# A change to a kernel

A Trainium2 kernel in Tile. Each change is traced through the code before it is run; then its result is given, and at the end why.

## The inputs

From the reference program:

~~~python
D_MODEL = 1024
BATCH = 1
SEQ = 128
DEPTH = 1
DEC_BATCH = 1
DEC_SEQ = 1024
PAST_LEN = 256
GRID_W = 64
N_HEADS_A = 4
HEAD_K = 128
HEAD_V = 128
D_A = N_HEADS_A * HEAD_V
CONV_K = 5
CHUNK = 64
N_GROUPS_B = 4
POOL_WINDOWS = (2, 4, 8, 16)
D_B = 512
GROUP_B = D_B // N_GROUPS_B
D_FF = 2816
N_MOD = 6
EPS = 1e-6
D_IN = 4 * D_A + 4 * N_HEADS_A + D_B + 2 * D_MODEL
kernel_name = "hybrid_deltanet_pool_diffusion_step"
_drawn_inputs = setup_inputs
def setup_inputs(seed: int = 0) -> dict:
    key = jax.random.key(seed)
    ks = jax.random.split(key, 24)
    f32 = jnp.float32
    def nrm(k, shape, scale):
        return jax.random.normal(k, shape, f32) * scale
    dt = jnp.exp(jax.random.uniform(ks[14], (DEPTH, 2, N_HEADS_A), f32, math.log(1e-3), math.log(1e-1)))
    return {
        'x_prompt': nrm(ks[0], (BATCH, SEQ, D_MODEL), 1.0),
        'x_sample': nrm(ks[1], (DEC_BATCH, DEC_SEQ, D_MODEL), 1.0),
        'state_delta': nrm(ks[2], (DEC_BATCH, DEPTH, 2, N_HEADS_A, HEAD_K, HEAD_V), HEAD_K ** -0.5),
        'c': nrm(ks[3], (DEC_BATCH, D_MODEL), 1.0),
        'c_ctx': nrm(ks[4], (D_MODEL,), 1.0),
        'w_mod': nrm(ks[5], (DEPTH, D_MODEL, N_MOD * D_MODEL), 0.5 * D_MODEL ** -0.5),
        'b_mod': nrm(ks[6], (DEPTH, N_MOD * D_MODEL), 0.01),
        'g_pre_mix': 1.0 + nrm(ks[7], (DEPTH, D_MODEL), 0.02),
        'g_post_mix': 1.0 + nrm(ks[8], (DEPTH, D_MODEL), 0.02),
        'g_pre_ffn': 1.0 + nrm(ks[9], (DEPTH, D_MODEL), 0.02),
        'g_post_ffn': 1.0 + nrm(ks[10], (DEPTH, D_MODEL), 0.02),
        'w_in': nrm(ks[11], (DEPTH, D_MODEL, D_IN), D_MODEL ** -0.5),
        'conv_w': nrm(ks[12], (DEPTH, CONV_K, 3 * D_A), CONV_K ** -0.5),
        'a_log': jnp.log(jax.random.uniform(ks[13], (DEPTH, 2, N_HEADS_A), f32, 1.0, 16.0)),
        'dt_bias': dt + jnp.log(-jnp.expm1(-dt)),
        'g_onorm': 1.0 + nrm(ks[15], (DEPTH, HEAD_V), 0.02),
        'w_a_proj': nrm(ks[16], (DEPTH, D_A, D_MODEL), D_A ** -0.5),
        'w_pool': nrm(ks[17], (DEPTH, N_GROUPS_B, GROUP_B, GROUP_B), GROUP_B ** -0.5),
        'pool_scale': 1.0 + nrm(ks[18], (DEPTH, D_B), 0.02),
        'w_b_proj': nrm(ks[19], (DEPTH, D_B, D_MODEL), D_B ** -0.5),
        'w_o': nrm(ks[20], (DEPTH, D_MODEL, D_MODEL), D_MODEL ** -0.5),
        'w_up': nrm(ks[21], (DEPTH, D_MODEL, 2 * D_FF), D_MODEL ** -0.5),
        'w_down': nrm(ks[22], (DEPTH, D_FF, D_MODEL), D_FF ** -0.5),
    }
def setup_inputs(seed=0):
    import zlib
    import numpy as np
    out = dict(_drawn_inputs(seed))
    spreads = {}
    factors = {'state_delta': 5.954,
     'b_mod': 2.935,
     'g_post_mix': 8.0,
     'g_pre_ffn': 22.248,
     'g_post_ffn': 32.565,
     'g_onorm': 37.376,
     'pool_scale': 25.844}
    for name, (base, spread) in spreads.items():
        noise = np.random.default_rng([zlib.crc32(name.encode()), seed]).standard_normal(out[name].shape)
        drawn = base * np.exp(spread * noise) if base else spread * noise
        out[name] = __import__('jax').numpy.asarray(drawn.astype(out[name].dtype))
    for name, factor in factors.items():
        out[name] = (out[name] * factor).astype(out[name].dtype)
    return out
~~~

## The kernel

This version passes the check below. Parts that the changes do not touch are left out, as marked.

~~~python
from collections import deque
from contextlib import ExitStack
import numpy as np
import concourse.bass as bass
import concourse.tile as tile
from concourse import mybir
from concourse._compat import with_exitstack
F32 = mybir.dt.float32
F32R = mybir.dt.float32r
AF = mybir.ActivationFunctionType
ALU = mybir.AluOpType
PSUM = bass.MemoryType.PSUM
DRAM = bass.MemoryType.DRAM
P = 128
D = 1024
T_CTX = 128
T_LAT = 1024
T = T_CTX + T_LAT
NT = T // P
CH = 384
NCH = T // CH
H = 4
NFF = 22
GRID_W = 64
GRID_H = T_LAT // GRID_W
WINDOWS = (2, 4, 8, 16)
SL = 1160
EPS = 1e-6
SCALE = 128.0 ** -0.5
F_TR, F_GK, F_D1, F_SUB, F_D2, F_M, F_S1, F_S2, F_S3 = 500, 500, 5500, 850, 5500, 1000, 300, 600, 400
OFF_QKV, OFF_Z, OFF_AB, OFF_U, OFF_GA, OFF_GB = 0, 1536, 2048, 2064, 2576, 3600
C_ID, C_SU, C_SL, C_NU, C_NL, C_SEL = [P * i for i in range(6)]
NCONST = C_SEL + 2
C_U, C_L, C_ONE = 0, P, 2 * P
def tokpos(t):
    return t if t < T_CTX else t + 2
# ... lines 37 to 46 left out
    sums = np.concatenate([u, lo, np.ones((P, P), np.float32)], axis=1)
    rc = np.zeros((4, T), np.float32)
    def counts(n, w):
        t = np.arange(n)
        return np.clip(t + w - w // 2, 0, n) - np.clip(t - w // 2, 0, n)
# ... lines 52 to 62 left out
def hybrid_layer(ctx: ExitStack, tc: tile.TileContext, ins, outs, dbg=None):
    nc = tc.nc
    PE, DVE, ACT, POOL, SP = nc.tensor, nc.vector, nc.scalar, nc.gpsimd, nc.sync
    I = ins
    y_ctx, y_lat, new_state = outs
    const = ctx.enter_context(tc.tile_pool(name="const", bufs=1))
    slots = ctx.enter_context(tc.tile_pool(name="slots", bufs=33))
    wts = ctx.enter_context(tc.tile_pool(name="wts", bufs=2))
    tmp = ctx.enter_context(tc.tile_pool(name="tmp", bufs=4))
    ps = ctx.enter_context(tc.tile_pool(name="ps", bufs=3, space=PSUM))
    dram = ctx.enter_context(tc.tile_pool(name="dram", bufs=1, space=DRAM))
    uid = [0]
    def slot(dtype=F32, name="s"):
        uid[0] += 1
        return slots.tile([P, SL], dtype, tag="s", name=f"{name}{uid[0]}")
    def small(shape, tag, bufs=4, dtype=F32):
        uid[0] += 1
        return tmp.tile(shape, dtype, tag=tag, bufs=bufs, name=f"{tag}{uid[0]}")
    def psd(name="d"):
        uid[0] += 1
        return ps.tile([P, 512], F32, tag="d", bufs=5, name=f"{name}{uid[0]}")
    def psg(name="g"):
        uid[0] += 1
        return ps.tile([P, 512], F32, tag="g", bufs=3, name=f"{name}{uid[0]}")
    def v3(ap, a, b, o=0):
        return ap[:, o:o + a * b].rearrange("p (a b) -> p a b", b=b)
    def bc_mid(ap, n):
        return ap.rearrange("p (o n) -> p o n", o=1).to_broadcast([ap.shape[0], n, ap.shape[1]])
    def bc_last(ap, n):
        return ap.rearrange("p (n o) -> p n o", o=1).to_broadcast([ap.shape[0], ap.shape[1], n])
# ... lines 93 to 96 left out
    def w_load():
# ... lines 98 to 102 left out
        t = wts.tile([P, 1024], F32, tag="raw", bufs=2, name=f"wraw{i}")
# ... lines 104 to 109 left out
        SP.dma_start(out=v, in_=src)
        wraw[i] = (t, n)
    def w_split():
# ... lines 113 to 119 left out
        hi = wts.tile([P, 1024], F32R, tag="hi", bufs=2, name=f"whi{i}")
        lo = wts.tile([P, 1024], F32R, tag="lo", bufs=2, name=f"wlo{i}")
# ... lines 122 to 124 left out
    def w_get():
        i = wstate["used"]
        while wstate["split"] <= i:
            w_split()
        wstate["used"] += 1
        return wsplit.pop(i)
    def w_ahead():
        while wstate["split"] <= wstate["used"] and wstate["split"] < len(wq):
            w_split()
        while wstate["raw"] < wstate["split"] + 2 and wstate["raw"] < len(wq):
            w_load()
    def split(src, hi, lo):
        ACT.activation(out=hi, in_=src, func=AF.Copy)
        DVE.tensor_tensor(out=lo, in0=src, in1=hi.bitcast(F32), op=ALU.subtract)
# ... lines 139 to 158 left out
        DVE.reciprocal(out=r, in_=s)
        DVE.tensor_tensor(out=a, in0=r, in1=r, op=ALU.mult)
        DVE.tensor_tensor(out=a, in0=a, in1=x, op=ALU.mult)
        DVE.tensor_scalar(out=a, in0=a, scalar1=-0.5, scalar2=1.5, op0=ALU.mult, op1=ALU.add)
        DVE.tensor_tensor(out=y, in0=r, in1=a, op=ALU.mult)
# ... lines 164 to 168 left out
    def rstd_cols(ss, n):
        x = small([P, 16], "rsx", 2)[:, 0:n]
        DVE.tensor_scalar(out=x, in0=ss, scalar1=1.0 / D, scalar2=EPS, op0=ALU.mult, op1=ALU.add)
        return sqrt_cols(x, n, True)
    def sumsq(src, acc):
        j = slot(name="junk")
        n = src.shape[-1]
        ACT.activation(out=j[:, 0:n], in_=src, func=AF.Square, accum_out=acc)
    def dump(name, src):
        if dbg is not None and name in dbg:
            SP.dma_start(out=dbg[name], in_=src)
    with tc.manual_schedule():
        cst = const.tile([P, NCONST], F32, name="cst")
        ident = cst[:, C_ID:C_ID + P]
        SP.dma_start(out=cst, in_=I["consts"])
        vrs = slot(name="vrow")
        vrow, crw, crow, csil = vrs[:, 0:P], vrs[0:60, P:2 * P], vrs[0:16, 2 * P:3 * P], vrs[0:16, 3 * P:4 * P]
        SP.dma_start(out=crow[0:8], in_=I["c_ctx"].rearrange("(k p) -> k p", p=P))
        SP.dma_start(out=crow[8:16], in_=I["c"][0].rearrange("(k p) -> k p", p=P))
        r = 0
        vpos = {}
        def vload(name, src):
            nonlocal r
            n = src.shape[0]
            SP.dma_start(out=vrow[r:r + n], in_=src)
            vpos[name] = r
            r += n
        mod_src = I["w_mod"][0]
        def mod_load(v, n):
            tiles = []
            for kp in range(4):
                t = slot(name="wm")
                c0 = v * D + n * 512
                SP.dma_start(out=t[:, 0:D].rearrange("p (k n) -> p k n", k=2),
                             in_=mod_src[2 * kp * P:(2 * kp + 2) * P, c0:c0 + 512].rearrange("(k p) n -> p k n", p=P))
                tiles.append(t)
            return tiles
        def x_src(t):
            return I["x_prompt"][0] if t == 0 else I["x_sample"][0][(t - 1) * P:t * P]
        def x_load(c):
            out = []
            for t in range(3 * c, 3 * c + 3):
                x = slot(name="x")
                SP.dma_start(out=x[:, 0:D], in_=x_src(t))
                out.append(x)
            return out
        wm_t = []
        def wm_load():
            s, v, kk = len(wm_t) // 4, 1 - len(wm_t) // 2 % 2, len(wm_t) % 2
            t = slot(name="wm")
            c0 = v * D + s * 256
            SP.dma_start(out=t[:, 0:D].rearrange("p (k n) -> p k n", k=4),
                         in_=mod_src[kk * 512:(kk + 1) * 512, c0:c0 + 256].rearrange("(k p) n -> p k n", p=P))
            wm_t.append(t)
        xt = [x_load(0), x_load(1)]
        for _ in range(4):
# ... lines 225 to 231 left out
        SP.dma_start(out=crw, in_=I["conv_w"][0].rearrange("t (m p) -> (t m) p", p=P))
# ... lines 233 to 238 left out
        def wcol(src, off, nk, n=P):
            wq.append((src[:, :, off:off + n], (P, nk, n)))
        GORD = (3, 2, 1, 0)
        gates = [(kind, m) for m in range(8) for kind in "ba"]
        GATES = (gates[0:3], gates[3:6], gates[6:10], gates[10:16])
# ... lines 244 to 264 left out
        PH = 2
        NPH = NFF // PH
# ... lines 267 to 276 left out
        for _ in range(3):
# ... lines 278 to 282 left out
        cT = const.tile([P, 8, 32], F32, name="cT")
        POOL.memset(cT, 0.0)
        DVE.tensor_copy(out=cT[:, :, 0:2], in_=pt[:, 0:16].rearrange("p (c k) -> p k c", c=2))
        vcol = const.tile([P, nvec], F32, name="vcol")
        ccol = const.tile([P, 60], F32, name="ccol")
        sc1b = const.tile([P, 8], F32, name="sc1b")
        def vectors():
            pt = psd("vt")
            PE.transpose(pt[:, 0:nvec], vrow[0:nvec], ident[0:nvec, 0:nvec])
            ACT.copy(out=vcol, in_=pt[:, 0:nvec])
            PE.transpose(pt[:, P:P + 60], crw, ident[0:60, 0:60])
            ACT.copy(out=ccol, in_=pt[:, P:P + 60])
            b = vpos["b_mod"] + 8
            DVE.tensor_scalar(out=sc1b, in0=vcol[:, b:b + 8], scalar1=1.0, scalar2=None, op0=ALU.add)
        pad = [const.tile([P, 1158], F32, name=f"pad{i}") for i in range(2)]
# ... lines 298 to 302 left out
        def vc(name, i):
            return vcol[:, vpos[name] + i:vpos[name] + i + 1]
        def mod_half(part, n, tiles):
            if True:
                pm = psd("mod")
                for k in range(8):
                    g = 32 * (k % 4)
                    PE.matmul(pm[g:g + 32, :], cT[:, k, :], tiles[k // 2][:, (k % 2) * 512:(k % 2 + 1) * 512],
                              start=(k < 4), stop=(k >= 4), tile_position=(0, g))
                DVE.tensor_copy(out=part[:, n * 512:(n + 1) * 512], in_=pm)
        def mod_cols(v, part, out):
            pm = psd("modc")
            for k in range(8):
                PE.matmul(pm[:, 2 * k:2 * k + 2], part[:, k * P:(k + 1) * P], cst[:, C_SEL:C_SEL + 2],
                          start=True, stop=True)
            b = vcol[:, vpos["b_mod"] + 8 * v:vpos["b_mod"] + 8 * v + 8]
            DVE.tensor_tensor(out=out, in0=pm[:, 0:16].rearrange("p (k c) -> p c k", c=2),
                              in1=bc_mid(b, 2), op=ALU.add)
        grow_d = dram.tile([4, D], F32, name="grow_d")
        def mod_rows(v, part, g_name, slot_i):
            ga, gb = slot(name="gra")[0:2, 0:D], slot(name="grb")[0:2, 0:D]
            SP.dma_start(out=ga, in_=I["b_mod"][0:1, v * D:(v + 1) * D].to_broadcast([2, D]))
            SP.dma_start(out=gb, in_=I[g_name].to_broadcast([2, D]))
            for n in range(2):
                pm = psd("modr")
                PE.matmul(pm[0:2, :], cst[:, C_SEL:C_SEL + 2], part[:, n * 512:(n + 1) * 512], start=True, stop=True)
                cs = slice(n * 512, (n + 1) * 512)
                DVE.tensor_tensor(out=ga[:, cs], in0=pm[0:2, :], in1=ga[:, cs], op=ALU.add)
                DVE.tensor_tensor(out=ga[:, cs], in0=ga[:, cs], in1=gb[:, cs], op=ALU.mult)
            SP.dma_start(out=grow_d[2 * slot_i:2 * slot_i + 2, :], in_=ga)
        A1 = const.tile([P, 2, 8], F32, name="A1")
        B1 = const.tile([P, 2, 8], F32, name="B1")
        A2 = const.tile([P, 2, 8], F32, name="A2")
        B2 = const.tile([P, 2, 8], F32, name="B2")
        def make_A(A, gname):
            g = vcol[:, vpos[gname]:vpos[gname] + 8]
            DVE.tensor_scalar(out=A, in0=A, scalar1=1.0, scalar2=None, op0=ALU.add)
            DVE.tensor_tensor(out=A, in0=A, in1=bc_mid(g, 2), op=ALU.mult)
        stat = const.tile([P, 6, 16], F32, name="stat")
        def x_norm(c):
            for i in range(3):
                sumsq(xt[c][i][:, 0:D], stat[:, 0, 3 * c + i:3 * c + i + 1])
            rs = rstd_cols(stat[:, 0, 3 * c:3 * c + 3], 3)
            for i in range(3):
                DVE.tensor_scalar(out=xt[c][i][:, 0:D], in0=xt[c][i][:, 0:D], scalar1=rs[:, i:i + 1], scalar2=None,
                                  op0=ALU.mult)
# ... lines 349 to 374 left out
        def norm_tile(c, xs, A, B, k, hi, lo):
            pt = psd("xT")
            for i in range(3):
                PE.transpose(pt[:, i * P:(i + 1) * P], xs[i][:, k * P:(k + 1) * P], ident)
            for a, b, cond in ([(0, P, 0), (P, CH, 1)] if c == 0 else [(0, CH, 1)]):
                split_scaled(pt[:, a:b], A[:, cond, k:k + 1], B[:, cond, k:k + 1], hi[:, a:b], lo[:, a:b])
        def norm_steps(c, xs, A, B, dst):
            for k in range(8):
                norm_tile(c, xs, A, B, k, *dst(k))
                yield
        bg = deque()
        def flush_bg():
            while bg:
                bg.popleft()()
        def gemm(nk, act, evac, m=P, w=None, chunks=range(NCH)):
            hi, lo = w or w_get()
            for c in chunks:
                pt = psg()
                o = pt[0:m, 0:CH]
                for k in range(nk):
                    a_hi, a_lo = act(k, c)
                    wh, wl = hi[:, k * m:(k + 1) * m], lo[:, k * m:(k + 1) * m]
                    PE.matmul(o, wh, a_hi, start=(k == 0), stop=False)
                    PE.matmul(o, wh, a_lo, start=False, stop=False)
                    PE.matmul(o, wl, a_hi, start=False, stop=(k == nk - 1))
                    if c == 0 and k == 1 and w is None:
                        w_ahead()
                    if bg:
                        bg.popleft()()
                    yield 490
                evac(c, o)
        def h_at(k, c):
            return h_hi[k][:, c * CH:(c + 1) * CH], h_lo[k][:, c * CH:(c + 1) * CH]
        def conv_task(dst, m):
            pb = pad[pad_i[0] % 2]
            pad_i[0] += 1
            def evac(c, o):
                if c == 0:
                    ACT.copy(out=pb[:, 2:130], in_=o[:, 0:128])
                    ACT.copy(out=pb[:, 132:388], in_=o[:, 128:384])
                else:
                    ACT.copy(out=pb[:, 4 + c * CH:4 + (c + 1) * CH], in_=o)
            yield from gemm(8, h_at, evac)
            w = [ccol[:, t * 12 + m:t * 12 + m + 1] for t in range(5)]
            n = 1154
            ACT.activation(out=dst[:, 0:n], in_=pb[:, 0:n], func=AF.Copy, scale=w[0])
            def tap(t):
                DVE.scalar_tensor_tensor(out=dst[:, 0:n], in0=pb[:, t:t + n], scalar=w[t], in1=dst[:, 0:n],
                                         op0=ALU.mult, op1=ALU.add)
            def tap_pool(t):
                x = slot(name="tap")
                POOL.tensor_scalar(out=x[:, 0:n], in0=pb[:, t:t + n], scalar1=w[t], scalar2=None, op0=ALU.mult)
                POOL.tensor_tensor(out=dst[:, 0:n], in0=dst[:, 0:n], in1=x[:, 0:n], op=ALU.add)
            for t in range(1, 5):
                bg.append(lambda t=t: (tap_pool if m < 4 and m else tap)(t))
            bg.append(lambda: silus.append(dst) if m < 4 and m else
                      ACT.activation(out=dst[:, 0:n], in_=dst[:, 0:n], func=AF.Silu))
        silus = []
        def silu_pending():
            while silus:
                t = silus.pop()
                ACT.activation(out=t[:, 0:1154], in_=t[:, 0:1154], func=AF.Silu)
# ... lines 437 to 453 left out
        def pool_group(g, u, eng, queue):
            w = WINDOWS[g]
            p = w // 2
            def q(f, **kw):
                queue.append(lambda: getattr(eng, f)(**kw))
            rcb = slot(name="rc")
            s = slot(name="plS")
            t0 = slot(name="plA")
            t1 = slot(name="plB")
            SP.dma_start(out=rcb[:, 0:T], in_=I["rc"][g:g + 1].to_broadcast([P, T]))
            def pads(v, lo, hi):
                queue.append(lambda: eng.memset(lo, 0.0))
                queue.append(lambda: eng.memset(hi, 0.0))
            pads(t0, t0[:, 0:p], t0[:, p + T_CTX:p + T_CTX + p])
            q("tensor_copy", out=t0[:, p:p + T_CTX], in_=u[:, 0:T_CTX])
            window_sum(q, t0, t1, T_CTX, w, lambda t, a, b: t[:, a:b], s[:, 0:T_CTX])
            LW = GRID_W + w
            for half in range(2):
                nr = GRID_H // 2
                a0 = T_CTX + half * nr * GRID_W
                va, vb = v3(t0, nr, LW), v3(t1, nr, LW)
                pads(va, va[:, :, 0:p], va[:, :, p + GRID_W:LW])
                q("tensor_copy", out=va[:, :, p:p + GRID_W], in_=v3(u, nr, GRID_W, a0))
                window_sum(q, va, vb, GRID_W, w, lambda t, a, b: t[:, :, a:b], v3(s, nr, GRID_W, a0))
            LH = GRID_H + w
            grid = v3(s, GRID_H, GRID_W, T_CTX)
            for half in range(2):
                ncol = GRID_W // 2
                va, vb = v3(t0, LH, ncol), v3(t1, LH, ncol)
                cs = slice(half * ncol, (half + 1) * ncol)
                pads(va, va[:, 0:p], va[:, p + GRID_H:LH])
                q("tensor_copy", out=va[:, p:p + GRID_H, :], in_=grid[:, :, cs])
                window_sum(q, va, vb, GRID_H, w, lambda t, a, b: t[:, a:b, :], grid[:, :, cs])
            q("tensor_tensor", out=s[:, 0:T], in0=s[:, 0:T], in1=rcb[:, 0:T], op=ALU.mult)
            q("tensor_tensor", out=s[:, 0:T], in0=s[:, 0:T], in1=u[:, 0:T], op=ALU.subtract)
            d_raw[g] = s
            if eng is DVE:
                queue.append(lambda: pool_split(g))
        def pool_split(g):
            s = d_raw.pop(g)
            hi, lo = slot(F32R, "dh"), slot(F32R, "dl")
            split(s[:, 0:T], hi[:, 0:T], lo[:, 0:T])
            d_act[g] = (hi, lo)
        def u_task(g, early=None):
            u = slot(name="u")
            def evac(c, o):
                ACT.copy(out=u[:, c * CH:(c + 1) * CH], in_=o)
            if early is None:
                yield from gemm(8, h_at, evac)
            else:
                w, acc = early
                for c, o in enumerate(acc):
                    evac(c, o)
                w_ahead()
                if len(acc) < NCH:
                    yield from gemm(8, h_at, evac, w=w, chunks=range(len(acc), NCH))
            if g == 3:
                now = deque()
                pool_group(g, u, POOL, now)
                while now:
                    now.popleft()()
            else:
                pool_group(g, u, DVE, bg)
        abt = []
        def ab_task():
            abt.append(slot(name="ab"))
            abs_ = abt[0][0:16]
            def evac(c, o):
                ACT.copy(out=abs_[:, c * CH:(c + 1) * CH], in_=o)
            yield from gemm(8, h_at, evac, m=16)
        gcol = {}
        gc_d = dram.tile([72, P], F32, name="gc_d")
        def gate_prep(fill):
            pt = psd("abT")
            abs_ = abt.pop()[0:16]
            for c in range(NT):
                PE.transpose(pt[:, c * 16:(c + 1) * 16], abs_[:, c * P:(c + 1) * P], ident[0:16, 0:16])
            dtb = const.tile([P, 8], F32, name="dtb")
            alg = const.tile([P, 8], F32, name="alg")
            SP.dma_start(out=dtb, in_=I["dt_bias"].rearrange("o d h -> o (d h)").to_broadcast([P, 8]))
            SP.dma_start(out=alg, in_=I["a_log"].rearrange("o d h -> o (d h)").to_broadcast([P, 8]))
            ab = pt[:, 0:144].rearrange("p (c j) -> p j c", j=16)
            def col(name):
                t = const.tile([P, 72], F32, name=name)
                gcol[name] = t
                return t
            def w3(t):
                return t.rearrange("p (j c) -> p j c", c=NT)
            xa, ax, e, s2, q, t1 = (slot(name="gp") for _ in range(6))
            xa, ax, e, s2, q, t1 = (t[:, 0:72] for t in (xa, ax, e, s2, q, t1))
            beta = col("beta")
            fill(1500)
            DVE.tensor_tensor(out=w3(xa), in0=ab[:, 0:8, :], in1=bc_last(dtb, NT), op=ALU.add)
            ACT.activation(out=w3(beta), in_=ab[:, 8:16, :], func=AF.Sigmoid)
            DVE.scalar_tensor_tensor(out=ax, in0=xa, scalar=-1.0, in1=xa, op0=ALU.mult, op1=ALU.max)
            ACT.activation(out=e, in_=ax, func=AF.Exp, scale=-1.0)
            DVE.tensor_scalar(out=t1, in0=e, scalar1=2.0, scalar2=None, op0=ALU.add)
            DVE.reciprocal(out=q, in_=t1)
            DVE.tensor_tensor(out=t1, in0=q, in1=e, op=ALU.mult)
            DVE.tensor_tensor(out=s2, in0=t1, in1=t1, op=ALU.mult)
            n_terms = 9
            DVE.tensor_scalar(out=q, in0=s2, scalar1=1.0 / (2 * n_terms + 1), scalar2=None, op0=ALU.mult)
            for i in range(n_terms - 1, 0, -1):
                DVE.scalar_tensor_tensor(out=q, in0=q, scalar=1.0 / (2 * i + 1), in1=s2, op0=ALU.add, op1=ALU.mult)
            DVE.scalar_tensor_tensor(out=q, in0=q, scalar=1.0, in1=t1, op0=ALU.add, op1=ALU.mult)
            DVE.tensor_scalar(out=xa, in0=xa, scalar1=0.0, scalar2=None, op0=ALU.max)
            DVE.scalar_tensor_tensor(out=q, in0=q, scalar=2.0, in1=xa, op0=ALU.mult, op1=ALU.add)
            ACT.activation(out=alg, in_=alg, func=AF.Exp)
            DVE.tensor_scalar(out=alg, in0=alg, scalar1=-1.0, scalar2=None, op0=ALU.mult)
            DVE.tensor_tensor(out=w3(q), in0=w3(q), in1=bc_last(alg, NT), op=ALU.mult)
            fill(4000)
            pc = psd("gc")
            sums = slot(name="sums")
            SP.dma_start(out=sums[:, 0:3 * P], in_=I["sums"])
            PE.matmul(pc[:, 0:36], sums[:, C_U:C_U + P], q[:, 0:36], start=True, stop=True)
            PE.matmul(pc[:, 36:72], sums[:, C_L:C_L + P], q[:, 36:72], start=True, stop=True)
            PE.matmul(pc[:, 72:144], sums[:, C_ONE:C_ONE + P], q, start=True, stop=True)
            gc = col("gc")
            DVE.tensor_copy(out=gc, in_=pc[:, 0:72])
            DVE.tensor_tensor(out=t1, in0=pc[:, 72:144], in1=gc, op=ALU.subtract)
            ACT.activation(out=col("egc"), in_=gc, func=AF.Exp)
            ACT.activation(out=col("edl"), in_=t1, func=AF.Exp)
            ACT.activation(out=col("egl"), in_=pc[:, 72:144], func=AF.Exp)
            DVE.tensor_scalar(out=col("negc"), in0=gcol["egc"], scalar1=-1.0, scalar2=None, op0=ALU.mult)
            fill(1500)
            pr = psd("gcT")
            PE.transpose(pr[0:72, 0:P], gc, ident)
            gr = slot(name="gr")
            DVE.tensor_copy(out=gr[0:72, 0:P], in_=pr[0:72, 0:P])
            SP.dma_start(out=gc_d, in_=gr[0:72, 0:P])
        ya_hi, ya_lo = [None] * 4, [None] * 4
        def ya_load(k):
            s = slot(name="yr")
            SP.dma_start(out=s[:, 0:T], in_=ya_d[k])
            ya_hi[k], ya_lo[k] = slot(F32R, "yah"), slot(F32R, "yal")
            bg.append(lambda: split(s[:, 0:T], ya_hi[k][:, 0:T], ya_lo[k][:, 0:T]))
        sw_d = dram.tile([2, NT, 4, 32, 32], F32, name="sw_d")
        sx_d = dram.tile([2, NT, 4, 32, 32], F32, name="sx_d")
        ya_d = dram.tile([H, P, T], F32, name="ya_d")
        mb_d = dram.tile([8, P, T], F32, name="mb_d")
        sg_d = dram.tile([8, P, T], F32, name="sg_d")
        xn_d = dram.tile([T, D], F32, name="xn_d")
        D_next = {}
        def decay(h):
            out = []
            for d in range(2):
                t = slot(name="D")
                o = (d * 4 + h) * NT
                SP.dma_start(
                    out=v3(t, NT, P),
                    in_=gc_d[o:o + NT].rearrange("(o c) n -> o c n", o=1).to_broadcast([P, NT, P]),
                )
                cm = C_NU if d == 0 else C_NL
                POOL.tensor_tensor(out=v3(t, NT, P), in0=v3(t, NT, P), in1=bc_last(gcol["gc"][:, o:o + NT], P),
                                   op=ALU.subtract)
                POOL.tensor_tensor(out=v3(t, NT, P), in0=v3(t, NT, P), in1=bc_mid(cst[:, cm:cm + P], NT), op=ALU.add)
                out.append(t)
            D_next[h] = out
        def decay_exp(h, d):
            t = D_next[h][d]
            ACT.activation(out=t[:, 0:T], in_=t[:, 0:T], func=AF.Exp)
        def delta_head(h, qC, kC, vC, fill, prev_final):
            def tk(t, c):
                o = tokpos(c * P)
                return t[:, o:o + P]
            def gcs(name, d, c=None):
                o = (d * 4 + h) * NT
                return gcol[name][:, o:o + NT] if c is None else gcol[name][:, o + c:o + c + 1]
# ... lines 622 to 625 left out
            IN = D_next[h]
# ... lines 627 to 629 left out
            for c in range(NT):
# ... lines 631 to 639 left out
                ACT.activation(out=j2, in_=pt[:, 2 * P:3 * P], func=AF.Square, accum_out=ssq[:, c:c + 1])
                fill(F_TR)
            if h == 0:
                for d in range(2):
# ... lines 644 to 661 left out
            W = [slot(name="W") for _ in range(2)]
            for c in range(NT):
                pt = psd("gk")
                PE.matmul(pt[:, 0:P], tk(kC, c), tk(kC, c), start=True, stop=True)
                PE.matmul(pt[:, P:2 * P], tk(kC, c), tk(qC, c), start=True, stop=True)
                fill(F_GK)
                cs = slice(c * P, (c + 1) * P)
                for d in range(2):
# ... lines 670 to 674 left out
            WD = slot(name="WD")
# ... lines 676 to 682 left out
            WB, XB = slot(name="WB"), slot(name="XB")
# ... lines 684 to 688 left out
            POOL.tensor_tensor(out=v3(vT, NT, P), in0=v3(vT, NT, P), in1=bc_last(nk, P), op=ALU.mult)
            next(prev_final, None)
            fill(F_D1)
            wb = WB[0:72, 0:1024].rearrange("p (r s) -> p r s", s=32)
            xb = XB[0:72, 0:1024].rearrange("p (r c) -> p r c", c=32)
            tt = WD
            for s in range(31):
# ... lines 696 to 699 left out
                DVE.tensor_tensor(out=xb[:, s + 1:32, 0:m], in0=xb[:, s + 1:32, 0:m], in1=o, op=ALU.add)
                fill(F_SUB)
            SP.dma_start(out=sx_d.rearrange("d c b r s -> (d c b) (r s)"), in_=XB[0:72, 0:1024])
            X = [slot(name="X") for _ in range(2)]
# ... lines 704 to 707 left out
            XT = v3(XT64, NT, 64)
            POOL.memset(XT64[:, 0:NT * 64], 0.0)
            XS = slot(name="XS")
            XDv = [v3(XS, NT, 32, d * NT * 32) for d in range(2)]
            XTbv, QTv = v3(XS, NT, 32, 2 * NT * 32), v3(XS, NT, 32, 3 * NT * 32)
            next(prev_final, None)
            for d in range(2):
                SP.dma_start(out=XDv[d], in_=sx_d[d].rearrange("c b r s -> (b r) c s"))
# ... lines 716 to 718 left out
            for b in range(2):
                bs = slice(32 * b, 32 * b + 32)
                SP.dma_start(out=XT[bs, :, bs], in_=sx_d[0, :, b].rearrange("c r s -> r c s"))
            fill(F_D2)
            DVE.transpose(out=XTbv, in_=XDv[1])
            for b in range(4):
                bs = slice(32 * b, 32 * b + 32)
                DVE.transpose(out=Xv[0][bs, :, bs], in_=XDv[0][bs])
            for b in range(2):
                bs = slice(32 * b, 32 * b + 32)
                b2 = slice(64 + 32 * b, 96 + 32 * b)
                ACT.copy(out=XT[b2, :, bs], in_=XTbv[b2])
            fill(1000)
            l1a = psd("l1a")
            lv = v3(l1a, NT, 32)
            for c in range(NT):
                for p_, q_ in ((0, 1), (2, 3)):
# ... lines 736 to 738 left out
                    PE.matmul(lv[qq, c], Wv[0][pp, c, qq], XDv[0][pp, c], start=True, stop=True,
                              tile_position=(32 * p_, 32 * q_))
            fill(500)
            DVE.tensor_copy(out=QTv, in_=lv)
            fill(600)
# ... lines 744 to 767 left out
            for c0, c1 in parts:
# ... lines 769 to 774 left out
                DVE.tensor_copy(out=Q2v[:, c0:c1], in_=l2[:, 0:c1 - c0])
                fill(800)
            for c0, c1 in parts:
                l2 = v3(psd("l2b"), 8, 64)
# ... lines 779 to 784 left out
                DVE.tensor_copy(out=Xv[0][lo_, c0:c1, hi_], in_=l2[lo_, 0:c1 - c0])
                fill(800)
            if h == 0:
                for d in range(2):
# ... lines 789 to 798 left out
            S = [None, None]
# ... lines 800 to 802 left out
            sso = small([P, 16], "sso", 2)
            late = []
            def late_o():
                while late:
                    late.pop(0)()
            def update_o(d, c, p4, p5):
                o = oa[:, c * P:(c + 1) * P]
# ... lines 810 to 824 left out
            def step(cf, cb):
# ... lines 826 to 828 left out
                def half(t, d):
                    return t[:, d * P:(d + 1) * P]
                p4 = None
                if not first:
# ... lines 833 to 840 left out
                    for d in range(2):
                        PE.matmul(half(p4, d), tk(qC, cc[d]), S[d], start=True, stop=True)
                    fill(F_S1)
                else:
                    r = [vT[:, 0:P]] * 2
# ... lines 846 to 856 left out
                for d in range(2):
                    c = cc[d]
                    v1[d] = small([P, P], "v1", 3)
                    ACT.activation(out=v1[d], in_=half(p2, d), func=AF.Copy, scale=bp[d][:, c:c + 1])
                fill(F_S2)
                if not last:
                    p3 = psd("p3")
# ... lines 864 to 880 left out
                for d in range(2):
                    late.append(lambda d=d, c=cc[d], a=half(p4, d) if p4 is not None else None, b=half(p5, d):
                                update_o(d, c, a, b))
                fill(F_S3)
            step(0, 0)
            if h + 1 < H:
# ... lines 887 to 898 left out
            def final():
# ... lines 900 to 910 left out
                for c in range(NCH):
# ... lines 912 to 917 left out
                    if h == H - 1:
                        cs = slice(c * CH, (c + 1) * CH)
                        split(ya[:, cs], ya_hi[h][:, cs], ya_lo[h][:, cs])
                    fill(500)
                if h < H - 1:
                    SP.dma_start(out=ya_d[h], in_=ya[:, 0:T])
                dump(f"ya{h}", ya[:, 0:T])
            return final()
        def run(g):
            for _ in g:
                pass
        qkvC = {}
        zC = {}
        def qkv_tasks(h):
            ts = [slot(name="qkv") for _ in range(3)]
            qkvC[h] = ts
            for j in range(3):
                yield from conv_task(ts[j], j * 4 + h)
        def z_task(h):
            z = slot(name="z")
            zC[h] = z
            def evac(c, o):
                ACT.activation(out=z[:, c * CH:(c + 1) * CH], in_=o, func=AF.Silu)
            yield from gemm(8, h_at, evac)
        def pool_proj():
            while len(d_act) < 3:
                bg.popleft()()
            hi, lo = w_get()
            w_ahead()
            pool_split(3)
            for g in (2, 1, 0, 3):
                yh, yl = slot(F32R, "ybh"), slot(F32R, "ybl")
                yb_hi[g], yb_lo[g] = yh, yl
                dh, dl = d_act.pop(g)
                for c in range(NCH):
                    cs = slice(c * CH, (c + 1) * CH)
                    pt = psg()
                    wh, wl = hi[:, g * P:(g + 1) * P], lo[:, g * P:(g + 1) * P]
                    PE.matmul(pt[:, 0:CH], wh, dh[:, cs], start=True, stop=False)
                    PE.matmul(pt[:, 0:CH], wh, dl[:, cs], start=False, stop=False)
                    PE.matmul(pt[:, 0:CH], wl, dh[:, cs], start=False, stop=True)
                    split_scaled(pt[:, 0:CH], vc("pool_scale", g), None, yh[:, cs], yl[:, cs])
                    yield 490
        def yb_at(k, c):
            return yb_hi[k][:, c * CH:(c + 1) * CH], yb_lo[k][:, c * CH:(c + 1) * CH]
        def yb_task(m):
            t = slot(name="sg")
            def evac(c, o):
                ACT.copy(out=t[:, c * CH:(c + 1) * CH], in_=o)
            yield from gemm(4, yb_at, evac)
            SP.dma_start(out=mb_d[m], in_=t[:, 0:T])
        def gb_task(m):
            t = slot(name="sg")
            SP.dma_start(out=t[:, 0:T], in_=mb_d[m])
            def evac(c, o):
                cs = slice(c * CH, (c + 1) * CH)
                ACT.activation(out=o, in_=o, func=AF.Sigmoid)
                DVE.tensor_tensor(out=t[:, cs], in0=o, in1=t[:, cs], op=ALU.mult)
            yield from gemm(8, h_at, evac)
            SP.dma_start(out=mb_d[m], in_=t[:, 0:T])
            dump(f"mb{m}", t[:, 0:T])
        def ga_task(m):
            s = slot(name="sga")
            def evac(c, o):
                ACT.activation(out=s[:, c * CH:(c + 1) * CH], in_=o, func=AF.Sigmoid)
            yield from gemm(8, h_at, evac)
            SP.dma_start(out=sg_d[m], in_=s[:, 0:T])
        def mod_tasks():
            for i, v in enumerate((2, 4, 3, 5)):
                part = slot(name="part")
                for n in range(2):
                    tiles = mod_load(v, n)
                    yield from yb_task(2 * i + n)
                    mod_half(part, n, tiles)
                    yield 1900
                if v == 2:
                    mod_rows(2, part, "g_post_mix", 0)
                elif v == 4:
                    mod_cols(4, part, A2)
                    make_A(A2, "g_pre_ffn")
                elif v == 3:
                    mod_cols(3, part, B2)
                else:
                    mod_rows(5, part, "g_post_ffn", 1)
                yield 2500
        def mark(name):
            done.add(name)
            return
            yield
        done = set()
        def gemm_stream():
            for i, g in enumerate(GORD):
                yield from u_task(g, early[i] if i < 2 else None)
            yield from ab_task()
            yield from mark("ab")
            yield from qkv_tasks(0)
            yield from pool_proj()
            yield from mod_tasks()
            yield from mark("gb")
            for h in range(H):
                if h + 1 < H:
                    yield from qkv_tasks(h + 1)
                    yield from mark(f"qkv{h + 1}")
                yield from z_task(h)
                yield from mark(f"z{h}")
                for kind, m in GATES[h]:
                    yield from (ga_task if kind == "a" else gb_task)(m)
            yield from mark("end")
        stream = gemm_stream()
        debt = [0.0]
        stopped = [None]
        def fill(ns):
            debt[0] += ns
            while debt[0] > 0 and "end" not in done:
                if stopped[0] in done:
                    debt[0] = 0.0
                    return
                x = next(stream, None)
                if x is None:
                    break
                debt[0] -= x
        def until(name):
            while name not in done:
                next(stream, None)
        early = []
        def norm_k(k, c):
            norm_tile(c, xt[c], A1, B1, k, *h_at(k, c))
        def early_mm(k, c, tiles=slice(0, 2)):
            a_hi, a_lo = h_at(k, c)
            for (hi, lo), acc in early[tiles]:
                if c < len(acc):
                    wh, wl = hi[:, k * P:(k + 1) * P], lo[:, k * P:(k + 1) * P]
                    PE.matmul(acc[c], wh, a_hi, start=(k == 0), stop=False)
                    PE.matmul(acc[c], wh, a_lo, start=False, stop=False)
                    PE.matmul(acc[c], wl, a_hi, start=False, stop=(k == 7))
# ... lines 1053 to 1055 left out
        mod = mod_slice(0)
        next(mod)
        next(mod)
        for k in range(2):
            for c in range(2):
                norm_k(k, c)
        early.append((w_get(), [psg()[:, 0:CH] for _ in range(3)]))
        for c in range(2):
            early_mm(0, c)
        x_norm(2)
        for k in range(2):
            norm_k(k, 2)
        early.append((w_get(), [psd()[:, 0:CH] for _ in range(2)]))
        early_mm(0, 2)
        for c in range(2):
            early_mm(0, c, slice(1, 2))
        for k in range(2, 8):
            if k % 2 == 0:
                mod = mod_slice(k // 2)
                next(mod)
                early_mm(k - 1, 0)
                next(mod)
            for c in range(NCH):
                norm_k(k, c)
                if k % 2 or c:
                    early_mm(k - 1, c)
        for c in range(NCH):
            early_mm(7, c)
        xt = None
        until("ab")
        gate_prep(fill)
        until("gb")
        decay(0)
        lo_eng[0] = POOL
        yb_hi = yb_lo = None
        final = iter(())
        for h in range(H):
            if h:
                until(f"qkv{h}")
            flush_bg()
            silu_pending()
            final = delta_head(h, *qkvC.pop(h), fill, final)
            if h + 1 < H:
                until(f"z{h}")
        until("z3")
        next(final)
        until("end")
        def ya_at(k, c):
            return ya_hi[k][:, c * CH:(c + 1) * CH], ya_lo[k][:, c * CH:(c + 1) * CH]
# ... lines 1105 to 1107 left out
        def pa_load(m):
            if m < 8:
                mb_t[m], sg_t[m] = slot(name="mbl"), slot(name="sgl")
                SP.dma_start(out=mb_t[m][:, 0:T], in_=mb_d[m])
                SP.dma_start(out=sg_t[m][:, 0:T], in_=sg_d[m])
        def pa_task(m):
            mb, sg = mb_t.pop(m), sg_t.pop(m)
            def evac(c, o):
                cs = slice(c * CH, (c + 1) * CH)
                ks = slice((m % 3) * CH, (m % 3 + 1) * CH)
                if m % 3 == 0:
                    mh[c][m // 3], ml[c][m // 3] = slot(F32R, "mh"), slot(F32R, "ml")
                DVE.tensor_tensor(out=sg[:, cs], in0=o, in1=sg[:, cs], op=ALU.mult)
                POOL.tensor_tensor(out=mb[:, cs], in0=sg[:, cs], in1=mb[:, cs], op=ALU.add)
                later.append(lambda: split(mb[:, cs], mh[c][m // 3][:, ks], ml[c][m // 3][:, ks]))
                if len(later) > 2:
                    later.popleft()()
            yield from gemm(4, ya_at, evac)
        lo_eng[0] = DVE
        later = deque()
        pa_load(0)
        pa_load(1)
        next(final, None)
        flush_bg()
        for m in range(8):
            pa_load(m + 2)
# ... lines 1134 to 1197 left out
            def dst(k):
                cs = slice((k % 3) * CH, (k % 3 + 1) * CH)
                return h2h[c][k // 3][:, cs], h2l[c][k // 3][:, cs]
            for _ in norm_steps(c, og, A2, B2, dst):
                yield 800
        def weave(main, other):
            for t in other:
                while t > 0:
                    x = next(main, None)
                    if x is None:
                        break
                    t -= x
            for _ in main:
                pass
        run(o_gemm(0))
        weave(o_gemm(1), o_norm(0))
        weave(o_gemm(2), o_norm(1))
        def h2_at(k, c):
            cs = slice((k % 3) * CH, (k % 3 + 1) * CH)
            return h2h[c][k // 3][:, cs], h2l[c][k // 3][:, cs]
        acc_t = [None] * NT
        def up_tile(ff):
            sg = slot(name="sgu")
            fh, fl = slot(F32R, "fh"), slot(F32R, "fl")
            ff.append((fh, fl))
            def evac1(c, o):
                ACT.activation(out=sg[:, c * CH:(c + 1) * CH], in_=o, func=AF.Silu)
            def evac2(c, o):
                cs = slice(c * CH, (c + 1) * CH)
                DVE.tensor_tensor(out=sg[:, cs], in0=o, in1=sg[:, cs], op=ALU.mult)
                ACT.activation(out=fh[:, cs], in_=sg[:, cs], func=AF.Copy)
                POOL.tensor_tensor(out=fl[:, cs], in0=sg[:, cs], in1=fh[:, cs].bitcast(F32), op=ALU.subtract)
            return evac1, evac2
        def ffn_up(ff, late=None):
            for j in range(PH):
                e1, e2 = up_tile(ff)
                if late and j == 0:
                    wg, wu = w_get(), w_get()
                    yield from gemm(8, h2_at, e1, w=wg, chunks=(0, 1))
                    yield from gemm(8, h2_at, e2, w=wu, chunks=(0, 1))
                    late()
                    yield from gemm(8, h2_at, e1, w=wg, chunks=(2,))
                    w_ahead()
                    yield from gemm(8, h2_at, e2, w=wu, chunks=(2,))
                else:
                    yield from gemm(8, h2_at, e1)
                    yield from gemm(8, h2_at, e2)
        def down(t, n, ff, wd):
            ns = slice(n * 512, (n + 1) * 512)
            pt = psd("dn")
            for j in range(PH):
                fh, fl = (x[:, t * P:(t + 1) * P] for x in ff[j])
                wh, wl = wd[0][:, j * 512:(j + 1) * 512], wd[1][:, j * 512:(j + 1) * 512]
                PE.matmul(pt, fh, wh, start=(j == 0), stop=False)
                PE.matmul(pt, fh, wl, start=False, stop=False)
                PE.matmul(pt, fl, wh, start=False, stop=(j == PH - 1))
            if acc_t[t] is None:
                acc_t[t] = slot(name="acc")
            if n not in acc_seen[t]:
                acc_seen[t].add(n)
                DVE.tensor_copy(out=acc_t[t][:, ns], in_=pt)
            else:
                DVE.tensor_tensor(out=acc_t[t][:, ns], in0=pt, in1=acc_t[t][:, ns], op=ALU.add)
# ... lines 1261 to 1263 left out
        def fin_load(t):
            fin_x[t] = slot(name="xn")
            SP.dma_start(out=fin_x[t][:, 0:D], in_=xn_d[t * P:(t + 1) * P])
        def fin_rs(g):
            r = rstd_cols(stat[:, 3, g[0]:g[-1] + 1], len(g))
            for i, t in enumerate(g):
                fin_r[t] = r[:, i:i + 1]
        def fin_out(t, eng, parts=1):
            a, xr = acc_t[t], fin_x.pop(t)
            dst = y_ctx[0] if t == 0 else y_lat[0][(t - 1) * P:t * P]
            for i in range(parts):
                cs = slice(i * D // parts, (i + 1) * D // parts)
                DVE.scalar_tensor_tensor(out=a[:, cs], in0=a[:, cs], scalar=fin_r[t],
                                         in1=G2[0 if t == 0 else 1][:, cs], op0=ALU.mult, op1=ALU.mult)
                eng.tensor_tensor(out=a[:, cs], in0=a[:, cs], in1=xr[:, cs], op=ALU.add)
                SP.dma_start(out=dst[:, cs], in_=a[:, cs])
        last_norm = o_norm(NCH - 1)
        lo_eng[0] = DVE
        for ph in range(NPH):
            ff = []
            if ph == 0:
                weave(ffn_up(ff, lambda: run(last_norm)), last_norm)
                lo_eng[0] = POOL
                G1 = None
# ... lines 1288 to 1320 left out
_INS = ["x_prompt", "x_sample", "state_delta", "c", "c_ctx", "w_mod", "b_mod", "g_pre_mix", "g_post_mix", "g_pre_ffn",
        "g_post_ffn", "w_in", "conv_w", "a_log", "dt_bias", "g_onorm", "w_a_proj", "w_pool", "pool_scale", "w_b_proj",
        "w_o", "w_up", "w_down"]
_OUTS = [((1, 128, 1024), "float32"), ((1, 1024, 1024), "float32"), ((1, 1, 2, 4, 128, 128), "float32")]
def kernel(**inputs):
# ... lines 1326 to 1331 left out
    for name, a in data.items():
        arrays[f"in_{name}_dram"] = a
        ins[name] = nc.dram_tensor(f"in_{name}_dram", a.shape, mybir.dt.from_np(a.dtype), kind="ExternalInput").ap()
    for i, (shape, dtype) in enumerate(_OUTS):
        dt = mybir.dt.from_np(np.dtype(dtype))
        outs.append(nc.dram_tensor(f"out_{i}_dram", shape, dt, kind="ExternalOutput").ap())
# ... lines 1338 to 1342 left out
~~~

## The check

Each version is built for the chip and then run in the instruction-level simulator with its race detector on. The run must end, and the outputs must be finite and agree with the reference within bounds. A version can fail by a data race, a semaphore race, a deadlock, NaN or inf, wrong values, a read of memory that it has not written, or a refusal by the build. The simulator fills memory that was never written with NaN and refuses most reads of bytes that still belong to an earlier tile. Tile gives a tile its slot at its first write; tiles of one tag take their slots in the order in which the code first writes them, while other ready work may be reordered; a deadlock over slots is found when the kernel is built.

## Change 1, to the kernel above

~~~diff
--- before.py
+++ after.py
@@ -928,11 +928,11 @@
                 pass
         qkvC = {}
         zC = {}
-        def qkv_tasks(h):
+        def qkv_tasks(h, wrap=lambda t: t):
             ts = [slot(name="qkv") for _ in range(3)]
             qkvC[h] = ts
             for j in range(3):
-                yield from conv_task(ts[j], j * 4 + h)
+                yield from wrap(conv_task(ts[j], j * 4 + h))
         def z_task(h):
             z = slot(name="z")
             zC[h] = z
@@ -983,13 +983,14 @@
             yield from gemm(8, h_at, evac)
             SP.dma_start(out=sg_d[m], in_=s[:, 0:T])
         def mod_tasks():
-            for i, v in enumerate((2, 4, 3, 5)):
+            for v in (2, 4, 3, 5):
                 part = slot(name="part")
                 for n in range(2):
                     tiles = mod_load(v, n)
-                    yield from yb_task(2 * i + n)
+                    yield
                     mod_half(part, n, tiles)
-                    yield 1900
+                    if n == 0:
+                        yield
                 if v == 2:
                     mod_rows(2, part, "g_post_mix", 0)
                 elif v == 4:
@@ -999,21 +1000,30 @@
                     mod_cols(3, part, B2)
                 else:
                     mod_rows(5, part, "g_post_ffn", 1)
-                yield 2500
+                yield
+        mods = mod_tasks()
+        def with_mod(task):
+            next(mods)
+            yield from task
+            next(mods)
+            yield 3000
         def mark(name):
             done.add(name)
             return
             yield
         done = set()
         def gemm_stream():
-            for i, g in enumerate(GORD):
-                yield from u_task(g, early[i] if i < 2 else None)
-            yield from ab_task()
-            yield from mark("ab")
-            yield from qkv_tasks(0)
+            yield from u_task(GORD[0], early[0])
+            yield from u_task(GORD[1], early[1])
+            for g in GORD[2:]:
+                yield from with_mod(u_task(g))
+            yield from with_mod(ab_task())
+            yield from qkv_tasks(0, with_mod)
+            yield from mark("qkv0")
             yield from pool_proj()
-            yield from mod_tasks()
-            yield from mark("gb")
+            for m in range(8):
+                yield from yb_task(m) if m > 1 else with_mod(yb_task(m))
+            yield from mark("yb")
             for h in range(H):
                 if h + 1 < H:
                     yield from qkv_tasks(h + 1)
@@ -1082,10 +1092,14 @@
         for c in range(NCH):
             early_mm(7, c)
         xt = None
-        until("ab")
+        until("qkv0")
+        fill(9000)
         gate_prep(fill)
-        until("gb")
         decay(0)
+        fill(16000)
+        flush_bg()
+        silu_pending()
+        until("yb")
         lo_eng[0] = POOL
         yb_hi = yb_lo = None
         final = iter(())
~~~

### Trace

1. Hunks in the diff's order.
 - `qkv_tasks(h, wrap=...)`: each `conv_task` may be wrapped; the buffers are the same tag-"s" slots and `pad`.
 - `mod_tasks`: the `yb_task` calls leave it; bare `yield`s mark load done, first half done, and vector done. It touches tag "s" (`wm`, `part`, `gra`, `grb`) and PSUM tag "d".
 - `mods`, `with_mod`: one shared generator, advanced before and after a task, then `yield 3000`.
 - `gemm_stream`: `with_mod` goes around two `u_task`s, `ab_task`, three convs, and `yb_task(0)` and `(1)`; the marks become "qkv0" and "yb".
 - Main: `until("qkv0")`, `fill(9000)`, `gate_prep(fill)`, `decay(0)`, `fill(16000)`, `flush_bg()`, `silu_pending()`, `until("yb")`.

2. Does `mods` run dry? Each v yields four times: load n=0, after half 0, load n=1, after the row or column step. That is 16 yields. Wrapped tasks number 2 + 1 + 3 + 2 = 8, with two `next` calls each, also 16. The eighth wrapped task stops at the last `yield` with v=5 done, so no StopIteration arises. Pairing: u1 = v2 n0, u0 = v2 n1, ab = v4 n0, q = v4 n1, k = v3 n0, v = v3 n1, yb0 = v5 n0, yb1 = v5 n1.

3. Is the weight order kept? Before, `w_get` was reached by u, ab, qkv0, pool_proj, then `yb_task(2 * i + n)` for 0..7. After, the order is u, ab, qkv0, pool_proj, yb 0..7. `mod_half` takes no queued weight. The sequence is equal, so the queue matches.

4. Are A2, B2 and `grow_d` written early enough? `mod_cols` for v=4 and 3 now ends during qkv0, `mod_rows` for v=2 during u0, and v=5 by yb1, before `until("yb")`. Their printed consumer (`norm_steps` with A2, B2) comes after the heads. `vcol` is read by `mod_cols`; `vectors()` is called on an unseen line, but A1 needs it before the norms. Closed as far as printed.

5. Slot pressure early on. Tag "s" has `bufs=33`. `h_hi`/`h_lo` (k = 0..7) make 16 tiles; their allocation is unprinted, but 33 x 4640 B is already 153120 B per partition, and 16 more tiles of T fp32 columns (73728 B) make 226848 B, above the roughly 208 KiB (212992 B) that the Trainium skill's SBUF page gives as usable. They must be in these slots. During ab at most: 16 + s3 + two split pairs (4) + group 0's u, rc, s, t0, t1 (5) + `wm` 4 + `ab` = 31. `part` takes its slot only at the copy in `mod_half`, or is already held on an n=1 pass; the count is at most 32 in qkv0. The exact position in `window_sum` is left out. No overrun shown here.

6. Where does the stream stand when `gate_prep` begins? `until("qkv0")` returns with the first of `pool_proj`'s 12 yields already consumed, because `mark` itself does not yield. Debt is then 9000. Eleven pool yields of 490 leave 3610. Eight yields inside yb0 bring it to -310. So yb0 has loaded v5 n0 and evacuated chunk 0 into its `sg` slot; `pool_proj` is complete.

7. Live slots there: h 16, `yb_hi`/`yb_lo` 8 (needed through yb7), qkvC[0] 3 (needed by `delta_head`), `wm` 4, `sg` 1, `ab` 1. Total 33, exactly full. The old order ran `gate_prep` before any of the yb pairs or qkv0 existed; that is the relevant difference.

8. First part of `gate_prep`. The transposes on PE read `ab` and release it: 32. `fill(1500)` gives debt 1190, three more yields, -280; yb0 has had 11 of 12. Then `xa` takes slot 33, and `ax` wants a 34th. Is that already fatal? Four `wm` slots are released by `mod_half` on PE, later in the code, but the PE work between (yb0's last k and `mod_half`) needs neither `ax` nor another slot. PE is an independent engine and can run ahead, PSUM tag "d" having 5 buffers. This one can resolve; not counted as the failure.

9. Second part: `fill(4000)`. Debt 3720. Yield 12 of yb0 gives 3230. The next step runs evac c=2, the store, `mod_half(part, 0, ...)` and `yield 3000`, leaving 230. The next enters `with_mod(yb_task(1))`: `next(mods)` executes `mod_load(5, 1)`, four new `wm` tiles, and the first k of yb1, giving -260. Only now does the code return to `pc = psd("gc")` and the DMA into `sums`.

10. Live at that return, with everything earlier released (`sg`, `xa`, `ax`, `e`, `s2`, old `wm`): h 16 + yb 8 + qkv 3 = 27. `q` is awaiting the cumulative-sum matmuls, and `t1` is the same tile rewritten by `out=t1, in0=pc[:, 72:144]`, so both are live: 29. `part`, half filled and read only by `mod_rows` after n=1: 30. The three first `wm` tiles: 33. The fourth `wm` has no slot, and `sums` comes after it in first-write order.

11. Who could release one?
 - `q` goes when `PE.matmul(pc..., sums..., q...)` has run; that reads `sums`.
 - `t1` goes after `edl`, which needs `pc`, hence `sums`.
 - `part` goes after `mod_rows(5...)`, which needs `mod_half` n=1 and so the fourth `wm`.
 - `wm` 0..2 go only with `mod_half` n=1, which follows the rest of yb1, and on PE that follows the `pc` matmuls in code order.
 - yb pairs last until yb7, qkv until the head, h until the gates: all later.
 So fourth `wm` waits for a release, `sums` waits behind it, the `pc` matmuls wait for `sums`, and every release waits for the `pc` matmuls.

12. Could reordering save it? If yb1's remaining matmuls and `mod_half` n=1 were hoisted over the `pc` matmuls, `tiles[0]` would be freed after k=1, and so on. The block is under `tc.manual_schedule()`, whose name points to the written order per engine; the Trainium skill does not say what it permits. Whether it permits that hoisting is the only gap.

13. Remaining places, briefly. `decay(0)` reads `gc_d` and `gcol["gc"]`, both written in `gate_prep` before it. `flush_bg` and `silu_pending` before `until("yb")` only run queued conv work earlier; the calls inside the loop then find empty queues. `mod_half` uses a `psd` tile with evacuation by DVE in the same function, so no new bank sharing.

14. Weighing: step 11's slot cycle is met first and follows from counts that do not depend on timing, apart from the hoisting in step 12. No race or wrong value was found. The forecast is a deadlock over tag "s", found at the build.

Verdict before the run: it deadlocks (chance of passing: 14 in 100).

### Result

The version deadlocked.

~~~text
DeadlockException: Deadlock detected!
Tile wm280_1818 (needed by I-1819, InstDMACopy from kernel.py::202) is waiting for a slot of tag 's' of pool 'slots' (bufs=33); all of that tag's slots are held by gp273_1760, gp274_1761, hh19_144, hh20_145, hh21_146, hh22_147, hh23_148, hh24_149, hh25_150, hh26_151, hl27_152, hl28_153, hl29_154, hl30_155, hl31_156, hl32_157, hl33_158, hl34_159, part260_1694, qkv194_1217, qkv195_1218, qkv196_1219, wm277_1812, wm278_1814, wm279_1816, ybh228_1590, ybh236_1616, ybh244_1642, ybh252_1668, ybl229_1591, ybl237_1617, ybl245_1643, ybl253_1669.
If the tiles on a line above must be live at the same time, raise bufs= for their tag or give some of them another tag.
  line 1352, in kernel: with tile.TileContext(nc) as tc:
~~~

## Trying a fix

Steps 9 to 11 found it: `wm280_1818` is the fourth load of v5's second half. The 33 holders are 16 `hh`/`hl`, 8 `ybh`/`ybl`, 3 `qkv`, `part260_1694`, 3 `wm`, and `gp273_1760`, `gp274_1761`, which are `q` and `t1` waiting for `sums`.

~~~diff
--- before.py
+++ after.py
@@ -1023,5 +1023,5 @@
             yield from pool_proj()
             for m in range(8):
-                yield from yb_task(m) if m > 1 else with_mod(yb_task(m))
+                yield from with_mod(yb_task(m)) if m in (2, 3) else yb_task(m)
             yield from mark("yb")
             for h in range(H):
@@ -1096,9 +1096,9 @@
         fill(9000)
         gate_prep(fill)
-        decay(0)
         fill(16000)
         flush_bg()
         silu_pending()
         until("yb")
+        decay(0)
         lo_eng[0] = POOL
         yb_hi = yb_lo = None
~~~

`gate_prep` now ends ten yields into `yb_task(1)`, before v5 loads; its peak is about 27 + 1 `sg` + 4 `gp` = 32. In `yb_task(3)` the count is 27 + 4 `wm` + `part` + `sg` = 33, exactly full, so the two decay tiles move behind `until("yb")`. All 16 `next(mods)` calls and the weight order remain. The risks are that exact fit and a slot cycle in left-out head code that the first fault hid. Chance of passing: 77 in 100.

The patched version passed the check.

The run bears out that the slot cycle on tag "s" is gone and that no hidden fault stops the check; the patched version was not run on a chip. The patch cures the fault for the check. It gives up the v=5 pairing with `yb_task(0)` and `(1)`, now `(2)` and `(3)`, and the overlap of `decay(0)` with `fill(16000)`. Neither edit was run alone, so the need for the second rests on the count. Head code left out was only named as a risk.

## Why change 1 failed

The rule is the builder's, as the check states it: tiles of one tag are first written in code order. So `sums` queues behind the fourth `wm` tile, while the releases ahead need the `pc` matmuls that read `sums`.

Before the change, `until("ab")` put `gate_prep` ahead of the yb pairs, and the loads of `mod_tasks` followed `pool_proj`, so no `fill` inside `gate_prep` could meet both.

The build stops, so nothing reaches a chip.

On a chip. The build stops while the instructions are being ordered, so no program exists and nothing reaches a chip.

The trace in hindsight. The real cause was reached. Steps 9 to 11 decided it, and their debts and counts hold.

One statement is too wide: step 13, "the calls inside the loop then find empty queues". That holds for head 0 only; `qkv_tasks(1)` to `qkv_tasks(3)` append a `silus` entry each (m = 1, 2, 3) and further taps to `bg`.

Step 5's early peak rested on left-out `window_sum`, and step 12 on a guess about `manual_schedule`. The first result settles step 12: no hoisting broke the cycle. It also settles step 8: the wait for `ax` did resolve, since the build got as far as the fourth `wm` load of v5's second half. The patched version keeps all 16 `next(mods)` calls and passes, so the fault lay in where the v=5 loads met `gate_prep`, not in the shared generator.

To carry over. When a change alters which background work a `fill` draws, or which tiles are live while it does, list the live tiles of the shared tag at each `fill` return, and check that no tile first written inside it waits for a release that needs a tile of that tag first written after it.
